# A change to a kernel

A Trainium2 kernel in Tile for eight cores. Each change is traced through the code before it is run; then its result is given, and at the end why.

## The reference

~~~python
import jax, jax.numpy as jnp
from jax import lax
import numpy as np
D_MODEL = 1024
BATCH = 1
SEQ = 1024
DEPTH = 1
CHUNK = 128
GM_GROUPS = 8
GM_WIDTH = 512
GM_GROUP_DIM = GM_WIDTH // GM_GROUPS
N_HEADS = 8
N_KV_HEADS = 2
HEAD_DIM = 64
Q_PER_KV = N_HEADS // N_KV_HEADS
Q_WIDTH = N_HEADS * HEAD_DIM
KV_WIDTH = N_KV_HEADS * HEAD_DIM
WINDOW = 128
BLOCK = 128
N_BRANCH = 2
D_FF = ((-(-8 * D_MODEL // 3) + 255) // 256) * 256
IN_WIDTH = 2 * GM_WIDTH + Q_WIDTH + 2 * KV_WIDTH + N_BRANCH * D_MODEL
N_MOD = 6
EPS = 1e-6
NEG_INF = -1e30
kernel_name = "hybrid_gmlp_swa_alibi_adaln_encoder"
def rmsnorm(x, gain):
    xf = x.astype(jnp.float32)
    y = xf * lax.rsqrt(jnp.mean(xf * xf, axis=-1, keepdims=True) + EPS)
    return (y * gain.astype(jnp.float32)).astype(x.dtype)
def alibi_slopes():
    h = jnp.arange(1, N_HEADS + 1, dtype=jnp.float32)
    return jnp.exp2(-8.0 * h / N_HEADS)
def gmlp_branch(u, v, v_gain, w_s, b_s):
    b, s, _ = u.shape
    u = jax.nn.gelu(u)
    v = rmsnorm(jax.nn.gelu(v), v_gain)
    v = v.reshape(b, s // CHUNK, CHUNK, GM_GROUPS, GM_GROUP_DIM)
    mixed = jnp.einsum('gts,bnsgc->bntgc', w_s, v) + b_s.T[None, None, :, :, None]
    return u * mixed.reshape(b, s, GM_WIDTH)
def window_attention_branch(q, k, v, q_gain, k_gain, sink):
    b, s, _ = q.shape
    nb = s // BLOCK
    q = rmsnorm(q.reshape(b, s, N_HEADS, HEAD_DIM), q_gain)
    k = rmsnorm(k.reshape(b, s, N_KV_HEADS, HEAD_DIM), k_gain)
    v = v.reshape(b, s, N_KV_HEADS, HEAD_DIM)
    qb = q.reshape(b, nb, BLOCK, N_KV_HEADS, Q_PER_KV, HEAD_DIM)
    def band(t):
        tp = jnp.pad(t, ((0, 0), (BLOCK, BLOCK), (0, 0), (0, 0)))
        tp = tp.reshape(b, nb + 2, BLOCK, N_KV_HEADS, HEAD_DIM)
        return jnp.concatenate([tp[:, :-2], tp[:, 1:-1], tp[:, 2:]], axis=2)
    kb, vb = band(k), band(v)
    logits = jnp.einsum('bnqkgd,bnskd->bnkgqs', qb, kb).astype(jnp.float32) * (HEAD_DIM ** -0.5)
    qi = jnp.arange(BLOCK)[:, None]
    kj = jnp.arange(3 * BLOCK)[None, :]
    dist = jnp.abs(kj - BLOCK - qi)
    kpos = jnp.arange(nb)[:, None] * BLOCK - BLOCK + jnp.arange(3 * BLOCK)[None, :]
    valid = (dist <= WINDOW)[None] & ((kpos >= 0) & (kpos < s))[:, None, :]
    slopes = alibi_slopes().reshape(N_KV_HEADS, Q_PER_KV)
    bias = -slopes[:, :, None, None] * dist.astype(jnp.float32)[None, None]
    logits = jnp.where(valid[None, :, None, None], logits + bias[None, None], NEG_INF)
    sink_logit = jnp.broadcast_to(
        sink.astype(jnp.float32).reshape(1, 1, N_KV_HEADS, Q_PER_KV, 1, 1),
        logits.shape[:-1] + (1,))
    probs = jax.nn.softmax(jnp.concatenate([logits, sink_logit], axis=-1), axis=-1)[..., :-1]
    out = jnp.einsum('bnkgqs,bnskd->bnqkgd', probs.astype(vb.dtype), vb)
    return out.reshape(b, s, Q_WIDTH)
def hybrid_layer(x, c, w_ada, b_ada, norm1_g, w_in, gm_v_g, gm_w_s, gm_b_s,
                 q_norm_g, k_norm_g, attn_sink, w_a, w_b, w_o, norm2_g,
                 w_ffn_in, w_ffn_out):
    mod = jax.nn.silu(c) @ w_ada + b_ada
    sh1, sc1, gt1, sh2, sc2, gt2 = jnp.split(mod[:, None, :], N_MOD, axis=-1)
    h = rmsnorm(x, norm1_g) * (1.0 + sc1) + sh1
    z = h @ w_in
    cuts = np.cumsum([GM_WIDTH, GM_WIDTH, Q_WIDTH, KV_WIDTH, KV_WIDTH, D_MODEL]).tolist()
    u, v, q, k, va, gate_a, gate_b = jnp.split(z, cuts, axis=-1)
    a_out = gmlp_branch(u, v, gm_v_g, gm_w_s, gm_b_s) @ w_a
    b_out = window_attention_branch(q, k, va, q_norm_g, k_norm_g, attn_sink) @ w_b
    merged = jax.nn.sigmoid(gate_a) * a_out + jax.nn.sigmoid(gate_b) * b_out
    x = x + gt1 * (merged @ w_o)
    h2 = rmsnorm(x, norm2_g) * (1.0 + sc2) + sh2
    f_gate, f_up = jnp.split(h2 @ w_ffn_in, 2, axis=-1)
    x = x + gt2 * ((jax.nn.silu(f_gate) * f_up) @ w_ffn_out)
    return x
def setup_float32(seed: int = 0) -> dict:
    key = jax.random.key(0)
    ks = jax.random.split(key, 20)
    f32 = jnp.float32
    def nrm(k, shape, scale):
        return jax.random.normal(k, shape, f32) * scale
    def gain(k, shape):
        return 1.0 + 0.02 * jax.random.normal(k, shape, f32)
    L, D = DEPTH, D_MODEL
    return {
        "x": nrm(ks[0], (BATCH, SEQ, D), 1.0),
        "c": nrm(ks[1], (BATCH, D), 1.0),
        "w_ada": nrm(ks[2], (L, D, N_MOD * D), 0.5 * D ** -0.5),
        "b_ada": nrm(ks[3], (L, N_MOD * D), 0.02),
        "norm1_g": gain(ks[4], (L, D)),
        "w_in": nrm(ks[5], (L, D, IN_WIDTH), D ** -0.5),
        "gm_v_g": gain(ks[6], (L, GM_WIDTH)),
        "gm_w_s": nrm(ks[7], (L, GM_GROUPS, CHUNK, CHUNK), CHUNK ** -0.5),
        "gm_b_s": gain(ks[8], (L, GM_GROUPS, CHUNK)),
        "q_norm_g": gain(ks[9], (L, HEAD_DIM)),
        "k_norm_g": gain(ks[10], (L, HEAD_DIM)),
        "attn_sink": nrm(ks[11], (L, N_HEADS), 0.5),
        "w_a": nrm(ks[12], (L, GM_WIDTH, D), GM_WIDTH ** -0.5),
        "w_b": nrm(ks[13], (L, Q_WIDTH, D), Q_WIDTH ** -0.5),
        "w_o": nrm(ks[14], (L, D, D), D ** -0.5),
        "norm2_g": gain(ks[15], (L, D)),
        "w_ffn_in": nrm(ks[16], (L, D, 2 * D_FF), D ** -0.5),
        "w_ffn_out": nrm(ks[17], (L, D_FF, D), D_FF ** -0.5),
    }
def reference_float32(x, c, w_ada, b_ada, norm1_g, w_in, gm_v_g, gm_w_s, gm_b_s,
              q_norm_g, k_norm_g, attn_sink, w_a, w_b, w_o, norm2_g,
              w_ffn_in, w_ffn_out):
    for l in range(DEPTH):
        x = hybrid_layer(x, c, w_ada[l], b_ada[l], norm1_g[l], w_in[l], gm_v_g[l],
                         gm_w_s[l], gm_b_s[l], q_norm_g[l], k_norm_g[l], attn_sink[l],
                         w_a[l], w_b[l], w_o[l], norm2_g[l], w_ffn_in[l], w_ffn_out[l])
    return x
_drawn_inputs = setup_float32
def setup_float32(seed=0):
    import zlib
    import numpy as np
    out = dict(_drawn_inputs(seed))
    spreads = {}
    factors = {'b_ada': 2.792,
     'norm1_g': 8.0,
     'gm_v_g': 8.0,
     'gm_b_s': 8.0,
     'q_norm_g': 8.0,
     'k_norm_g': 8.0,
     'attn_sink': 8.0,
     'norm2_g': 8.0}
    for name, (base, spread) in spreads.items():
        noise = np.random.default_rng([zlib.crc32(name.encode()), seed]).standard_normal(out[name].shape)
        drawn = base * np.exp(spread * noise) if base else spread * noise
        out[name] = __import__('jax').numpy.asarray(drawn.astype(out[name].dtype))
    for name, factor in factors.items():
        out[name] = (out[name] * factor).astype(out[name].dtype)
    return out
def setup_inputs():
    return {k: jnp.asarray(v).astype(jnp.bfloat16) for k, v in setup_float32(0).items()}
def reference(**inputs):
    out = reference_float32(**{k: v.astype(jnp.float32) for k, v in inputs.items()})
    return jax.tree.map(lambda v: v.astype(jnp.bfloat16), out)
~~~

## The kernel

This version passes the check below. Parts that the changes do not touch are left out, as marked.

~~~python
import numpy as np
import ml_dtypes
import concourse.bass as bass
import concourse.tile as tile
from concourse import mybir
from concourse.masks import make_identity
from concourse.replica_groups import logical_to_physical_core_id as l2p
from concourse.libnrt import get_dma_mask_from_physical, CoreAddress
F32 = mybir.dt.float32
BF = mybir.dt.bfloat16
ALU = mybir.AluOpType
AF = mybir.ActivationFunctionType
ET = mybir.EngineType
MUL, ADD, MIN, POW = ALU.mult, ALU.add, ALU.min, ALU.pow
EPS = 1e-6
NFT = 11
SPLIT = (1, 1, 1, 2)
PIECES = ((0, 0, 256), (0, 256, 256), (1, 0, 256), (1, 256, 256))
def input_shard_spec():
    return {
        "x": (None, ("core_a", "core_b"), None),
        "c": (None, ("core_a", "core_b", "hbm")),
        "w_ada": (None, ("core_a", "core_b", "hbm"), None),
        "gm_v_g": (None, "hbm"),
        "gm_w_s": (None, "hbm", None, None),
        "gm_b_s": (None, "hbm", None),
        "attn_sink": (None, "hbm"),
        "w_a": (None, None, "hbm"),
        "w_b": (None, None, "hbm"),
        "w_o": (None, "hbm", None),
        "w_ffn_out": (None, "hbm", None),
    }
def route(arm, dst_rank):
    base = arm.logical - arm.logical % 8
    to = l2p(base + dst_rank, arm.node_id_4)
    a = CoreAddress.from_physical(to)
    return dict(pid=a.pnc, routing_id=a.rid, dma_engine_mask=get_dma_mask_from_physical(arm.pa.phys, to))
def bias_table():
    tab = np.zeros((8, 128, 768), np.float32)
# ... lines 40 to 51 left out
def kernel(tc, ins, outs):
    nc = tc.nc
    V, S, G, PE, SP = nc.vector, nc.scalar, nc.gpsimd, nc.tensor, nc.sync
# ... lines 55 to 57 left out
    def after(d, other):
        tc.add_manual_dep(d.ins, other.ins.name, mybir.DependencyInfo(mybir.DependencyClass.Sync, mybir.DependencyReason.DATA), reason="queue depth")
    def load(dst, src, depth=3, dep=None):
        d = SP.dma_start(out=dst, in_=src)
        if dep is not None:
            after(d, dep)
        elif depth and len(loads) >= depth:
            after(d, loads[-depth])
        loads.append(d)
        return d
    def small(dst, src):
        SP.dma_start(out=dst, in_=src)
    with tc.sbuf_pool(name="sb", bufs=1) as sb, tc.sbuf_pool(name="wk", bufs=2) as wk, \
            tc.psum_pool(name="ps", bufs=8) as pp, \
            tc.manual_schedule(engines={ET.PE, ET.DVE, ET.Activation, ET.Pool, ET.SP}):
        def T(name, shape, dt=BF, on=None):
            return sb.tile(shape, dt, name=name, tag=on or name)
        def bank(shape, dt=F32):
            return pp.tile(shape, dt, name="bank", tag="bank")
        cs = T("cs", [128, 1]); ada1 = T("ada1", [128, 2048]); ada2 = T("ada2", [128, 4096])
        xs = T("xs", [128, 2, 1024])
        wqkv = T("wqkv", [128, 8, 384]); wv = T("wv", [128, 8, 256]); wu = T("wu", [128, 8, 256])
        wga = T("wga", [128, 8, 512]); wgb = T("wgb", [128, 8, 512])
        ws = T("ws", [128, 4, 128]); wsT = T("wsT", [128, 4, 128])
        base = T("base", [128, 768]); bias = T("bias", [128, 4, 768])
        wa = T("wa", [128, 4, 512]); wb = T("wb", [128, 4, 512]); wo = T("wo", [128, 4, 1024])
        wfi = [T(f"wfi{c}", [128, 2, 8, 512]) for c in range(2)]
        wfos = []
        pack = T("pack", [64, 128]); packq = T("packq", [2, 128]); sink = T("sink", [128, 4]); vgain = T("vgain", [128, 256])
        bsb = T("bsb", [128, 2, 128])
        all1 = T("all1", [128, 8, 16], F32); all2 = T("all2", [128, 8, 32], F32)
        kv = T("kv", [128, 4, 192])
        svx = T("svx", [128, 2], F32); svr = T("svr", [128, 2], F32)
        ina = T("ina", [128, 2, 2, 128]); inb = T("inb", [128, 2, 2, 128])
        inar = T("inar", [128, 2, 2, 128]); inbr = T("inbr", [128, 2, 2, 128])
        prx = T("prx", [128, 2, 8, 128])
        erx = T("erx", [128, 2, 512])
        gat = [T(f"gat{q}", [128, 8, n]) for q, (blk, c0, n) in enumerate(PIECES)]
        xT = T("xT", [128, 2, 8, 128]); hT = T("hT", [128, 8, 256])
        w_ada = ins["w_ada"][0]
        small(cs[:], ins["c"][0, :].unsqueeze(1))
        S.dma_start(out=xs[:, 0, :], in_=ins["x"][0, 0:128, :])
        S.dma_start(out=ada1[:], in_=w_ada[:, 0:2048])
        S.dma_start(out=xs[:, 1, :], in_=ins["x"][0, 128:256, :])
        rows = [(pack[0:48, :], ins["b_ada"][0, :].rearrange("(k p) -> k p", p=128))]
        for i, nm in enumerate(("norm1_g", "norm2_g")):
            rows.append((pack[48 + 8 * i:56 + 8 * i, :], ins[nm][0, :].rearrange("(k p) -> k p", p=128)))
        late = []
        for i, nm in enumerate(("q_norm_g", "k_norm_g")):
            late.append((packq[i:i + 1, :].rearrange("p (d n) -> p d n", d=2), ins[nm][0:1, :].unsqueeze(1).to_broadcast([1, 2, 64])))
        late.append((sink[:], ins["attn_sink"][0, :].partition_broadcast(128)))
        pid = SP.partition_id()
        h = pid % 2
        w_in = ins["w_in"][0].rearrange("(k p) n -> p k n", p=128)
        load(wqkv[:, 0:4, 0:256], w_in[:, 0:4, bass.ds(1024 + h * 256, 256)], depth=0)
        def load_kv(k0, dep=None):
            for j in (0, 1):
                load(wqkv[:, k0:k0 + 4, 256 + j * 64:320 + j * 64], w_in[:, k0:k0 + 4, bass.ds(1536 + j * 128 + h * 64, 64)], depth=0, dep=dep)
        load_kv(0)
        warm = T("warm", [128, 512])
# ... lines 118 to 123 left out
        V.memset(oneb[:], 1.0)
        nhalf = T("nhalf", [128, 12], F32)
        V.memset(nhalf[:], -0.5)
        idf = T("idf", [128, 128], F32); idb = T("idb", [128, 128])
        make_identity(nc, idf[:])
        for dst, src in rows:
            G.dma_start(out=dst, in_=src)
        V.tensor_copy(idb[:], idf[:])
        tiny = T("tiny", [128, 1], F32)
        S.activation(tiny[:], nhalf[:, 0:1], AF.Gelu_apprx_tanh)
        wt = bank([128, 512])
        def heat(n):
            for _ in range(n):
                PE.matmul(wt[:], warm[:, 0:128], warm[:], start=True, stop=True)
        heat(8)
        with tc.collective(replica_groups=[list(range(8))], sems=20,
                           shared_outs=[t[:] for t in (all1, all2, svr, inar, inbr, prx, erx, *gat)] + [kv[:, 0, :], kv[:, 3, :]]) as cc:
            sem = list(cc.sems)
            hp = G.partition_id() % 2
            hq = PE.partition_id() % 2
            nsem = [0]
            def newsem():
                nsem[0] += 1
                return sem[nsem[0] - 1]
            def p2p(*pairs, wait=True):
                ss = [newsem() for _ in pairs]
                for arm in tc.SwitchCoreId([ET.Pool], n=128):
                    for (dst, src), s in zip(pairs, ss):
                        cc.remote_dma(dst, src, remote_sem=s, **route(arm, arm.logical % 8 ^ 1))
                def got():
                    for (dst, src), s in zip(pairs, ss):
                        cc.wait_inc(s, 16, acquire=[dst])
                return got() if wait else got
            def hops(arm, src_rank):
                return bin(get_dma_mask_from_physical(l2p(arm.logical - arm.logical % 8 + src_rank, arm.node_id_4), arm.pa.phys)).count("1")
            th = T("th", [128, 1], F32); thc = T("thc", [128, 1], F32); cb = T("cb", [128, 1])
            S.activation(th[:], cs[:], AF.Tanh, scale=0.5)
            V.tensor_scalar(thc[:], th[:], 0.5, 0.5, MUL, ADD)
            V.tensor_tensor(cb[:], thc[:], cs[:], MUL)
            xh = T("xh", [128, 2, 1024])
            ss = T("ssx", [128, 2, 2], F32); sm = T("smx", [128, 2], F32); rs = T("rsx", [128, 2], F32)
            def sumsq(i):
                S.activation(xh[:, i, 0:512], xs[:, i, 0:512], AF.Square, scale=1.0 / 32, accum_out=ss[:, i, 0:1])
                V.tensor_tensor_reduce(xh[:, i, 512:1024], xs[:, i, 512:1024], xs[:, i, 512:1024], 1.0 / 1024, EPS, MUL, ADD, accum_out=ss[:, i, 1:2])
            def rstd(i):
                V.tensor_tensor(sm[:, i:i + 1], ss[:, i, 0:1], ss[:, i, 1:2], ADD)
                G.tensor_tensor(rs[:, i:i + 1], sm[:, i:i + 1], nhalf[:, 0:1], POW)
            xr = [bank([128, 8, 128], BF) for _ in range(2)]
            xp = [bank([128, 8, 128], BF) for _ in range(2)]
            def xtrans(dst, src, i):
                for k in range(8):
                    PE.transpose(dst[i][:, k, :], src[:, i, k * 128:k * 128 + 128], idb[:])
            def gemv(w, n):
                m = bank([128, n])
                for j in range(n):
                    PE.matmul(m[:, j:j + 1], w[:, j * 128:j * 128 + 128], cb[:], start=True, stop=True)
                return m
            def spread(m, every, n, name):
                part = T("gm" + name, [128, n], F32)
                d = V.tensor_copy(part[:], m[:])
                sm_ = newsem()
                inc = cc.remote_dma_broadcast_einops(every[:], part[:], remote_sem=sm_, repeat="R p f -> S p R f")
                return d, lambda: cc.wait_inc(sm_, inc, acquire=[every[:]])
            def gather_mod(every, n, bias_, name):
                t = T("md" + name, [128, n], F32)
                V.tensor_reduce(t[:], every[:].rearrange("p r f -> p f r"), mybir.AxisListType.X, ADD)
                V.tensor_tensor(t[:], t[:], bias_, ADD)
                return t
            def xnorm(i):
                V.tensor_scalar(xh[:, i, :], xs[:, i, :], rs[:, i:i + 1], None, MUL)
            sumsq(0)
            rstd(0)
            xtrans(xr, xs, 0)
            xnorm(0)
            m1 = gemv(ada1, 16)
            sent1, got1 = spread(m1, all1, 16, "1")
            sumsq(1)
            for dst, src in late:
                S.dma_start(out=dst, in_=src)
            rstd(1)
            xtrans(xp, xh, 0)
            xtrans(xr, xs, 1)
            pk = bank([128, 64], BF)
            PE.transpose(pk[:], pack[:], idb[0:64, 0:64])
            vec = T("vec", [128, 64], F32)
            V.tensor_copy(vec[:], pk[:])
            for c in (8, 32):
                V.tensor_scalar(vec[:, c:c + 8], vec[:, c:c + 8], 1.0, None, ADD)
            got1()
            load(wqkv[:, 4:8, 0:256], w_in[:, 4:8, bass.ds(1024 + h * 256, 256)], dep=sent1)
            load_kv(4)
            load(base[:], tab[bass.ds(pid * 128, 128), :], depth=0)
            load(wv[:, 0:4, :], w_in[:, 0:4, bass.ds(512 + h * 256, 256)], depth=0)
            load(wv[:, 4:8, :], w_in[:, 4:8, bass.ds(512 + h * 256, 256)])
            load(wu[:, 0:4, :], w_in[:, 0:4, bass.ds(h * 256, 256)])
            load(wu[:, 4:8, :], w_in[:, 4:8, bass.ds(h * 256, 256)])
            smalls = []
            smalls.append((vgain[:], ins["gm_v_g"][0, :].partition_broadcast(128)))
            for par in (0, 1):
                smalls.append((bsb[par * 64:par * 64 + 64, :, :], ins["gm_b_s"][0].rearrange("(gp par) t -> par gp t", par=2)[par].partition_broadcast(64)))
            for w, col in ((wga, 1792), (wgb, 2816)):
                for k0 in (0, 2, 4, 6):
                    load(w[:, k0:k0 + 2, :], w_in[:, k0:k0 + 2, bass.ds(col + h * 512, 512)])
                    if smalls:
                        small(*smalls.pop(0))
                if w is wga:
                    load(ws[:], ins["gm_w_s"][0].rearrange("g t s -> t g s"))
            for k in range(0, 4096, 1024):
                load(ada2[:, k:k + 1024], w_ada[:, 2048 + k:3072 + k])
            for w, nm in ((wa, "w_a"), (wb, "w_b")):
                r = ins[nm][0]
                load(w[:, 0:2, :], r[bass.ds(h * 256, 256), :].rearrange("(k p) n -> p k n", p=128))
                load(w[:, 2:4, :], r[bass.ds(256 - h * 256, 256), :].rearrange("(k p) n -> p k n", p=128))
            for k in range(4):
                load(wo[:, k, :], ins["w_o"][0, k * 128:k * 128 + 128, :])
            w_fi = ins["w_ffn_in"][0].rearrange("(k p) n -> p k n", p=128)
            fi = lambda gu, c: w_fi[:, :, bass.ds(h * 1408 + gu * 2816 + c * 512, 512 if c < 2 else 384)]
            def load_fi(c):
                for k0 in (0, 2, 4, 6):
                    for gu in (0, 1):
                        load(wfi[c][:, gu, k0:k0 + 2, :], fi(gu, c)[:, k0:k0 + 2, :])
            def load_fi2():
                for gu, on in enumerate(("ada2", "wqkv")):
                    w = T(f"wfi2{gu}", [128, 8, 384], on=on)
                    wfi2.append(w)
                    for k0, k1 in ((0, 3), (3, 6), (6, 8)):
                        load(w[:, k0:k1, :], fi(gu, 2)[:, k0:k1, :])
            wfi2 = []
            def load_fo():
                places = ((0, 2, "xs"), (2, 2, "xh"), (4, 2, "ada1"), (6, 2, "wv"), (8, 2, "wu"), (10, 1, "hT"))
                ws_ = [T(f"wfo{f0}", [128, nf, 1024], on=on) for f0, nf, on in places]
                for c0, off in ((512, 512 - h * 512), (0, h * 512)):
                    for w, (f0, nf, on) in zip(ws_, places):
                        src = ins["w_ffn_out"][0, f0 * 128:(f0 + nf) * 128, :].rearrange("(f p) n -> p f n", p=128)
                        load(w[:, :, c0:c0 + 512], src[:, :, bass.ds(off, 512)])
                for w, (f0, nf, on) in zip(ws_, places):
                    wfos.extend(w[:, f, :] for f in range(nf))
            load_fi(0)
            load_fi(1)
            md1 = gather_mod(all1, 16, vec[:, 0:16], "1")
            sh1 = md1[:, 0:8]
            a1 = T("a1", [128, 8], F32)
            V.tensor_tensor(a1[:], md1[:, 8:16], vec[:, 48:56], MUL)
            xnorm(1)
            heat(2)
            xtrans(xp, xh, 1)
            for k in range(8):
                for i in range(2):
                    if i == 0:
                        V.tensor_scalar(hT[:, k, 0:128], xp[0][:, k, :], a1[:, k:k + 1], sh1[:, k:k + 1], MUL, ADD)
                    else:
                        S.activation(hT[:, k, 128:256], xp[1][:, k, :], AF.Identity, bias=sh1[:, k:k + 1], scale=a1[:, k:k + 1])
            A = [bank([128, 384]) for _ in range(2)]
            VP = bank([128, 2, 256])
            def z_mm(out_, k, i, w):
                PE.matmul(out_, hT[:, k, i * 128:i * 128 + 128], w, start=k == 0, stop=k == 7)
            for k, i in [(0, 0), (1, 0)] + [(k + 2 * (1 - i), i) for k in range(6) for i in (1, 0)] + [(6, 1), (7, 1)]:
                z_mm(A[i][:], k, i, wqkv[:, k, :])
            uT = T("uT", [128, 2, 256])
            up = bank([128, 2, 256])
            qk = T("qk", [128, 2, 6, 64])
            ssk = T("ssk", [128, 2], F32); rk = T("rk", [128, 2], F32)
            ssq = T("ssq", [128, 2, 4], F32); rq = T("rq", [128, 2, 4], F32)
            gv = T("gv", [128, 2, 256]); vh = T("vh", [128, 2, 256])
            sqk = wk.tile([128, 2, 64], F32, name="sqk", bufs=1)
            sqq = [wk.tile([128, 4, 64], F32, name="sqq") for _ in range(2)]
            for i in range(2):
                S.activation(sqk[:, i, :], A[i][:, 256:320], AF.Square, scale=0.125, accum_out=ssk[:, i:i + 1])
            for i in range(2):
                S.activation(sqq[i][:], A[i][:, 0:256], AF.Square, scale=0.125)
            for i in range(2):
                S.activation(kv[:, 1 + i, 128:192], A[i][:, 320:384], AF.Copy)
            for j in range(4):
                V.tensor_scalar(bias[:, j, :], base[:], 2.0 ** -(j + 1), None, MUL)
# ... lines 298 to 329 left out
            for arm in tc.SwitchCoreId([ET.Pool], n=128):
                r = arm.logical % 8
                cc.remote_dma(kv[:, 3, :], kv[:, 1, :], remote_sem=sh, **route(arm, (r + 6) % 8))
                cc.remote_dma(kv[:, 0, :], kv[:, 2, :], remote_sem=sh, **route(arm, (r + 2) % 8))
                cc.wait_inc(sh, hops(arm, (r + 6) % 8) + hops(arm, (r + 2) % 8), acquire=[kv[:, 0, :], kv[:, 3, :]])
            S.activation(gv[:], VP[:], AF.Gelu_apprx_tanh)
            def vss(i):
                V.tensor_tensor_reduce(vh[:, i, :], gv[:, i, :], gv[:, i, :], 1.0, 0.0, MUL, ADD, accum_out=svx[:, i:i + 1])
            qT = T("qT", [128, 2, 2, 128])
            tq = bank([128, 2, 2, 128], BF)
            def qmul(i):
                V.tensor_tensor(qk[:, i, 0:4, :], A[i][:, 0:256].rearrange("p (a b) -> p a b", b=64), rq[:, i, :].unsqueeze(2).to_broadcast([128, 4, 64]), MUL)
            def qtrans(i):
                for hh in range(2):
                    PE.transpose(tq[:, i, hh, :], qk[:, i, 2 * hh:2 * hh + 2, :].rearrange("p a b -> p (a b)"), idb[:])
            def qevac(i):
                V.tensor_scalar(qT[:, i, :, :], tq[:, i, :, :], gqk[:, 0:1], None, MUL)
# ... lines 347 to 354 left out
            vss(1)
            got_sv = p2p((svr[:], svx[:]), wait=False)
            qmul(1)
            S.activation(uT[:], up[:], AF.Gelu_apprx_tanh)
# ... lines 359 to 361 left out
            def gate_mm(s, blk, gp=None, ts=range(4)):
                w = (wga, wgb)[s]
                gp = gp or bank([128, 4, 128])
                for t in ts:
                    for k in range(8):
                        PE.matmul(gp[:, t, :], w[:, k, t * 128:t * 128 + 128], hT[:, k, blk * 128:blk * 128 + 128], start=k == 0, stop=k == 7)
                return gp
            def gate(s, blk, gp=None, t0=0):
                S.activation(tg[s][:, blk, t0:4, :], (gp or gate_mm(s, blk))[:, t0:4, :], AF.Tanh, scale=0.5)
# ... lines 371 to 375 left out
            def logit(i, j):
                L = bank([128, 384])
                p0 = (j % 2) * 64
                PE.matmul(L[:], qT[p0:p0 + 64, i, j // 2, :], kv[p0:p0 + 64, i:i + 3, 0:128], start=True, stop=True)
                Ls[i, j] = L
            def smax(i, j):
                V.tensor_tensor_reduce(l2[j][:, 0:384], Ls[i, j][:], bias[:, j, i * 384:i * 384 + 384], 1.0, nsink[:, j:j + 1], ADD, MIN, accum_out=mn[:, i, j:j + 1])
                S.activation(pr[:, i, j, :], l2[j][:], AF.Exp, bias=mn[:, i, j:j + 1], scale=-1.0, accum_out=den[:, i, j:j + 1])
            def sdiv(i, j):
                V.reciprocal(rd[:, i, j:j + 1], den[:, i, j:j + 1])
                V.tensor_scalar(pr[:, i, j, 0:384], pr[:, i, j, 0:384], rd[:, i, j:j + 1], None, MUL)
            def ptrans(i):
                tps = []
                for hh in range(2):
                    tp = bank([128, 2, 3, 128], BF)
                    for jj in range(2):
                        for kb in range(3):
                            PE.transpose(tp[:, jj, kb, :], pr[:, i, 2 * hh + jj, kb * 128:kb * 128 + 128], idb[:])
                    tps.append(tp)
                return tps
            def pevac(i, hh, tps, eng):
                dst = pT[:, i, :, 2 * hh:2 * hh + 2, :].rearrange("p k j q -> p j k q")
                if eng is V:
                    V.tensor_copy(dst, tps[hh][:])
                else:
                    S.activation(dst, tps[hh][:], AF.Copy)
            def av_mm(i):
                O = bank([128, 2, 128])
                for par in range(2):
                    for kb in range(3):
                        PE.matmul(O[par * 64:par * 64 + 64, :, :], kv[:, i + kb, 128:192], pT[:, i, kb, par::2, :], start=kb == 0, stop=kb == 2)
                return O
            def av_send(i, O):
                V.tensor_copy(inb[:, i, :, :], O[:])
                return p2p((inbr[:, i, :, :], inb[:, i, :, :]), wait=False)
            ma = T("ma", [128, 2, 4, 128])
            mT = T("mT", [128, 2, 4, 128])
            def merge_mm(s, blk, t0, n):
                w, own, rcv = ((wa, ina, inar), (wb, inb, inbr))[s]
                ab = bank([128, n, 128])
                for t in range(n):
                    for k in range(4):
                        rhs = own[:, blk, k, :] if k < 2 else rcv[:, blk, k - 2, :]
                        PE.matmul(ab[:, t, :], w[:, k, (t0 + t) * 128:(t0 + t + 1) * 128], rhs, start=k == 0, stop=k == 3)
                return ab
            def merge_v(s, blk, t0, n, ab):
                dst = (ma, mT)[s][:, blk, t0:t0 + n, :]
                V.scalar_tensor_tensor(dst, tg[s][:, blk, t0:t0 + n, :], 1.0, ab[:], ADD, MUL)
                if s == 1:
                    V.tensor_tensor(dst, dst, ma[:, blk, t0:t0 + n, :], ADD)
            def merge(s, blk):
                n = 4 if s == 0 else 2
                for t0 in range(0, 4, n):
                    merge_v(s, blk, t0, n, merge_mm(s, blk, t0, n))
# ... lines 430 to 449 left out
            M = bank([128, 2, 2, 128])
# ... lines 451 to 456 left out
            mix = wk.tile([128, 2, 2, 128], F32, name="mix", bufs=1)
# ... lines 458 to 461 left out
            sdiv(0, 1)
            got_ina = p2p((inar[:], ina[:]), wait=False)
            sdiv(0, 2)
            sdiv(0, 3)
# ... lines 466 to 480 left out
            O = av_mm(0)
# ... lines 482 to 494 left out
            O = av_mm(1)
# ... lines 496 to 513 left out
            def wout(blk):
                po = [bank([128, 4, 128]) for _ in range(2)]
                for k0 in (0, 2):
                    for half in range(2):
                        for d in range(4):
                            for k in (k0, k0 + 1):
                                PE.matmul(po[half][:, d, :], wo[:, k, (half * 4 + d) * 128:(half * 4 + d + 1) * 128], mT[:, blk, k, :], start=k == 0 and d == 0, stop=k == 3 and d == 3)
                return po
            def wpost(blk, po):
                V.tensor_tensor(ptx[:, blk, 0:4, :], po[0][:], gt1h[:, 0:4].unsqueeze(2).to_broadcast([128, 4, 128]), MUL)
                for d in range(4, 8):
                    S.activation(ptx[:, blk, d, :], po[1][:, d - 4, :], AF.Copy, scale=gt1h[:, d:d + 1])
                p2p(*[(prx[:, blk, hf * 4:hf * 4 + 4, :], ptx[:, blk, hf * 4:hf * 4 + 4, :]) for hf in range(2)])
            rst = [T(f"rst{b}", [128, 128], F32) for b in range(2)]
            sq1s = []
            lo, hi = slice(0, 4), slice(4, 8)
            def xadd(blk, sl):
                V.tensor_tensor(x1[:, blk, sl, :], ptx[:, blk, sl, :], xT[:, blk, sl, :], ADD)
            def xsum(blk, sl):
                V.tensor_tensor(x1[:, blk, sl, :], x1[:, blk, sl, :], prx[:, blk, sl, :], ADD)
            def xa_s(blk):
                for d in range(4, 8):
                    S.activation(xa[:, blk, d, 0:128], x1[:, blk, d, :], AF.Copy, scale=a2[:, d:d + 1])
            def xa_v(blk):
                V.tensor_tensor(xa[:, blk, lo, 0:128], x1[:, blk, lo, :], a2[:, lo].unsqueeze(2).to_broadcast([128, 4, 128]), MUL)
            def square(blk):
                sq1 = wk.tile([128, 8, 128], BF, name="sq1")
                sq1s.append(sq1)
                S.activation(sq1[:], x1[:, blk, :, :], AF.Square)
            def own_cols(blk):
                G.tensor_copy(x1b[:, blk, :, :], x1[:, blk, bass.ds(hp * 4, 4), :])
            def stats(blk):
                st = bank([128, 1])
                for d in range(8):
                    PE.matmul(st[:], sq1s[blk][:, d, :], ones[:], start=d == 0, stop=d == 7)
                ms = wk.tile([128, 1], F32, name="ms2"); r2 = wk.tile([128, 1], F32, name="r2")
                V.tensor_scalar(ms[:], st[:], 1.0 / 1024, EPS, MUL, ADD)
                G.tensor_tensor(r2[:], ms[:], nhalf[:, 0:1], POW)
                return r2
            def spread_rows(blk, r2):
                dg = wk.tile([128, 128], F32, name="dg")
                V.tensor_scalar(dg[:], idf[:], r2[:, 0:1], None, MUL)
                rp = bank([128, 128])
                PE.matmul(rp[:], onesf[:], dg[:], start=True, stop=True)
                return rp
            def norm(blk, sl):
                V.tensor_tensor(hx[:, blk, sl, 0:128], xa[:, blk, sl, 0:128], rst[blk][:].unsqueeze(1).to_broadcast([128, 4, 128]), MUL)
            act = T("act", [128, 2, NFT, 128], on="bias")
            def ffn_in(blk, p, raw=False):
                gu = bank([128, 2, 129])
                for s in range(2):
                    w = wfi[p // 4][:, s, :, :] if p < 8 else wfi2[s]
                    for k in range(8):
                        PE.matmul(gu[:, s, :], w[:, k, (p % 4) * 128:(p % 4) * 128 + 128], (xa if raw else hx)[:, blk, k, :], start=k == 0, stop=k == 7)
                return gu
            todo = []
            def finish(keep=0):
                while len(todo) > keep:
                    blk, p, u, bu, sg = todo.pop(0)
                    V.scalar_tensor_tensor(act[:, blk, p, :], u, bu, sg[:], ADD, MUL)
            def ffn_act(blk, p, gu, raw=False):
                bg = wk.tile([128, 1], F32, name="bg", bufs=4)
                sg = wk.tile([128, 128], F32, name="sg", bufs=4)
                V.tensor_copy(bg[:], gu[:, 0, 128:129])
                g, u = gu[:, 0, 0:128], gu[:, 1, 0:128]
                if raw:
                    gr = wk.tile([128, 2, 128], F32, name="gr", bufs=3)
                    V.tensor_tensor(gr[:], gu[:, :, 0:128], rst[blk][:].unsqueeze(1).to_broadcast([128, 2, 128]), MUL)
                    g, u = gr[:, 0, :], gr[:, 1, :]
                S.activation(sg[:], g, AF.Silu, bias=bg[:, 0:1])
                todo.append((blk, p, u, gu[:, 1, 128:129], sg))
                finish(1)
            def residual(blk):
                tx = bank([128, 4, 128], BF)
                for d in range(4):
                    PE.transpose(tx[:, d, :], x1b[:, blk, d, :], idb[:])
                S.activation(x1t[:, blk, :], tx[:].rearrange("p a b -> p (a b)"), AF.Copy)
            def mm(blk, c0, n):
                op = bank([128, n])
                for f in range(NFT):
                    PE.matmul(op[:], act[:, blk, f, :], wfos[f][:, bass.ds(hq * 0 + c0, n)], start=f == 0, stop=f == NFT - 1)
                return op
            def ffn_out_other(blk):
                for c0 in (0, 256):
                    op = mm(blk, 512 + c0, 256)
                    S.activation(etx[:, blk, c0:c0 + 256], op[:], AF.Copy)
                    p2p((erx[:, blk, c0:c0 + 256], etx[:, blk, c0:c0 + 256]))
            def ffn_out_own(blk):
                bs = wk.tile([128, 512], F32, name="bs", bufs=1)
                for q, (b, c0, n) in enumerate(PIECES):
                    if b != blk:
                        continue
                    sl = slice(c0, c0 + n)
                    V.tensor_tensor(bs[:, sl], erx[:, blk, sl], gt2[:, sl], MUL)
                    V.tensor_tensor(bs[:, sl], bs[:, sl], x1t[:, blk, sl], ADD)
                    w = n // SPLIT[q]
                    for c in range(0, n, w):
                        op = mm(blk, c0 + c, w)
                        tm = wk.tile([128, 256], F32, name="tm")
                        V.tensor_tensor(tm[:, 0:w], op[:], gt2[:, c0 + c:c0 + c + w], MUL)
                        V.tensor_tensor(gat[q][:, 0, c:c + w], tm[:, 0:w], bs[:, c0 + c:c0 + c + w], ADD)
                mine = [(q, newsem()) for q, (b, c0, n) in enumerate(PIECES) if b == blk]
                for arm in tc.SwitchCoreId([ET.Pool], n=128):
                    r = arm.logical % 8
                    for q, s in mine:
                        if r:
                            w = PIECES[q][2] // SPLIT[q]
                            for c in range(0, PIECES[q][2], w):
                                cc.remote_dma(gat[q][:, r, c:c + w], gat[q][:, 0, c:c + w], remote_sem=s, **route(arm, 0))
                        else:
                            cc.wait_inc(s, SPLIT[q] * sum(hops(arm, o) for o in range(1, 8)), acquire=[gat[q][:, 1:8, :]])
                for q, s in mine:
                    b, c0, n = PIECES[q]
                    dst = out[0].rearrange("(a b p) (hh c) -> b p a hh c", b=2, p=128, hh=2)[blk][:, :, :, c0:c0 + n]
                    src = gat[q][:].rearrange("p (a hh) c -> p a hh c", hh=2)
                    for hh in range(2):
                        SP.dma_start(out=dst[:, :, hh, :], in_=src[:, :, hh, :], cond=pid < 1)
            wpost(0, wout(0))
            merge_v(1, 1, 0, 2, merge_mm(1, 1, 0, 2))
            xadd(0, lo)
            gate(1, 1, gate_mm(1, 1, gp11, (2, 3)), 2)
            S.activation(tiny[:], nhalf[:, 0:1], AF.Silu)
            xadd(0, hi)
            merge_v(1, 1, 2, 2, merge_mm(1, 1, 2, 2))
            xsum(0, hi)
            xa_s(0)
# ... lines 640 to 643 left out
            own_cols(0)
            x1t = T("x1t", [128, 2, 512], on="tga")
            etx = T("etx", [128, 2, 512], on="tgb")
            gt2 = T("gt2", [128, 512], F32, on="mT")
            gd = T("gd", [128, 4, 128], on="base")
            xadd(1, lo)
            raw = {}
# ... lines 651 to 657 left out
            xa_s(1)
            S.activation(rst[0][:], rp[:], AF.Copy)
            xsum(1, lo)
            xa_v(1)
            square(1)
            raw[0, 3] = ffn_in(0, 3, True)
            residual(0)
            own_cols(1)
            for p in (0, 1):
                raw[1, p] = ffn_in(1, p, True)
            for p in (0, 1, 2):
                ffn_act(0, p, raw[0, p], True)
            r2 = stats(1)
            norm(0, lo)
            raw[1, 2] = ffn_in(1, 2, True)
            raw[1, 3] = ffn_in(1, 3, True)
            rp = spread_rows(1, r2)
            S.activation(rst[1][:], rp[:], AF.Copy)
            norm(0, hi)
            ffn_act(0, 3, raw[0, 3], True)
            G.tensor_copy(gsel[:], md2[:, bass.ds(hp * 4 + 24, 4)])
            for p in range(4):
                ffn_act(1, p, raw[1, p], True)
                ffn_act(0, p + 4, ffn_in(0, p + 4))
                if p == 1:
                    norm(1, lo)
                    norm(1, hi)
            for p in range(4, 8):
                ffn_act(1, p, ffn_in(1, p))
                V.tensor_scalar(gd[:, p - 4, :], idb[:], gsel[:, p - 4:p - 3], None, MUL)
            residual(1)
            for p in range(8, NFT):
                ffn_act(0, p, ffn_in(0, p))
            gb = bank([128, 4, 128])
            PE.matmul(gb[:], oneb[:], gd[:], start=True, stop=True)
            S.activation(gt2[:], gb[:].rearrange("p a b -> p (a b)"), AF.Copy)
            gu = ffn_in(1, 8)
            finish()
# ... lines 696 to 704 left out
~~~

## The check

Each version is built for the chip and then run in the instruction-level simulator with its race detector on. The run must end, and the outputs must be finite and agree with the reference within bounds. A version can fail by a data race, a semaphore race, a deadlock, NaN or inf, wrong values, a read of memory that it has not written, or a refusal by the build. The simulator fills memory that was never written with NaN and refuses most reads of bytes that still belong to an earlier tile. Tile gives a tile its slot at its first write; tiles of one tag take their slots in the order in which the code first writes them, while other ready work may be reordered; a deadlock over slots is found when the kernel is built. The race detector takes semaphore waits and drains, with what follows from them, as order. Queue order serves between TensorE's matmuls and transposes, except in the row-tile case below; on another engine it does not order a compute instruction's write after an earlier compute instruction's read, whatever the distance. It also counts as data races, when nothing orders them, two engines on one PSUM bank and 32-partition quadrant, reads included; two matmuls from different row tiles of one tiling mode into one bank and quadrant; and two Pool instructions in which different Q7 cores both read or both write the same 16 partitions, the cores being counted from each operand's start partition. A wait on an engine's compute instruction covers its earlier compute instructions. Most reads of SBUF or PSUM bytes last written under another tensor's name are refused, padding included.

## Change 1, to the kernel above

~~~diff
--- before.py
+++ after.py
@@ -14,8 +14,7 @@
 MUL, ADD, MIN, POW = ALU.mult, ALU.add, ALU.min, ALU.pow
 EPS = 1e-6
 NFT = 11
-SPLIT = (1, 1, 1, 2)
-PIECES = ((0, 0, 256), (0, 256, 256), (1, 0, 256), (1, 256, 256))
+PIECES = ((0, 0, 2), (0, 2, 2), (1, 0, 1), (1, 1, 1), (1, 2, 1), (1, 3, 1))
 def input_shard_spec():
     return {
         "x": (None, ("core_a", "core_b"), None),
@@ -92,7 +91,7 @@
         inar = T("inar", [128, 2, 2, 128]); inbr = T("inbr", [128, 2, 2, 128])
         prx = T("prx", [128, 2, 8, 128])
         erx = T("erx", [128, 2, 512])
-        gat = [T(f"gat{q}", [128, 8, n]) for q, (blk, c0, n) in enumerate(PIECES)]
+        gat = [T(f"gat{q}", [128, 4, n, 2, 128]) for q, (blk, g0, n) in enumerate(PIECES)]
         xT = T("xT", [128, 2, 8, 128]); hT = T("hT", [128, 8, 256])
         w_ada = ins["w_ada"][0]
         small(cs[:], ins["c"][0, :].unsqueeze(1))
@@ -136,7 +135,7 @@
             for _ in range(n):
                 PE.matmul(wt[:], warm[:, 0:128], warm[:], start=True, stop=True)
         heat(8)
-        with tc.collective(replica_groups=[list(range(8))], sems=20,
+        with tc.collective(replica_groups=[list(range(8))], sems=22,
                            shared_outs=[t[:] for t in (all1, all2, svr, inar, inbr, prx, erx, *gat)] + [kv[:, 0, :], kv[:, 3, :]]) as cc:
             sem = list(cc.sems)
             hp = G.partition_id() % 2
@@ -169,12 +168,14 @@
                 V.tensor_tensor(sm[:, i:i + 1], ss[:, i, 0:1], ss[:, i, 1:2], ADD)
                 G.tensor_tensor(rs[:, i:i + 1], sm[:, i:i + 1], nhalf[:, 0:1], POW)
             xr = [bank([128, 8, 128], BF) for _ in range(2)]
-            xp = [bank([128, 8, 128], BF) for _ in range(2)]
+            xp = bank([128, 8, 128], BF)
+            xq = [bank([128, 4, 128]) for _ in range(2)]
+            dgx = T("dgx", [128, 128])
             def xtrans(dst, src, i):
                 for k in range(8):
-                    PE.transpose(dst[i][:, k, :], src[:, i, k * 128:k * 128 + 128], idb[:])
-            def gemv(w, n):
-                m = bank([128, n])
+                    PE.transpose(dst[:, k, :], src[:, i, k * 128:k * 128 + 128], idb[:])
+            def gemv(w, n, m=None):
+                m = m or bank([128, n])
                 for j in range(n):
                     PE.matmul(m[:, j:j + 1], w[:, j * 128:j * 128 + 128], cb[:], start=True, stop=True)
                 return m
@@ -193,19 +194,20 @@
                 V.tensor_scalar(xh[:, i, :], xs[:, i, :], rs[:, i:i + 1], None, MUL)
             sumsq(0)
             rstd(0)
-            xtrans(xr, xs, 0)
+            xtrans(xr[0], xs, 0)
             xnorm(0)
-            m1 = gemv(ada1, 16)
+            m1 = gemv(ada1, 16, wt[:, 0:16])
             sent1, got1 = spread(m1, all1, 16, "1")
             sumsq(1)
             for dst, src in late:
                 S.dma_start(out=dst, in_=src)
-            rstd(1)
+            vec = T("vec", [128, 64], F32)
+            V.tensor_tensor(sm[:, 1:2], ss[:, 1, 0:1], ss[:, 1, 1:2], ADD)
+            G.tensor_tensor(rs[:, 1:2], sm[:, 1:2], nhalf[:, 0:1], POW)
             xtrans(xp, xh, 0)
-            xtrans(xr, xs, 1)
             pk = bank([128, 64], BF)
             PE.transpose(pk[:], pack[:], idb[0:64, 0:64])
-            vec = T("vec", [128, 64], F32)
+            xtrans(xr[1], xs, 1)
             V.tensor_copy(vec[:], pk[:])
             for c in (8, 32):
                 V.tensor_scalar(vec[:, c:c + 8], vec[:, c:c + 8], 1.0, None, ADD)
@@ -251,28 +253,29 @@
             wfi2 = []
             def load_fo():
                 places = ((0, 2, "xs"), (2, 2, "xh"), (4, 2, "ada1"), (6, 2, "wv"), (8, 2, "wu"), (10, 1, "hT"))
-                ws_ = [T(f"wfo{f0}", [128, nf, 1024], on=on) for f0, nf, on in places]
-                for c0, off in ((512, 512 - h * 512), (0, h * 512)):
-                    for w, (f0, nf, on) in zip(ws_, places):
-                        src = ins["w_ffn_out"][0, f0 * 128:(f0 + nf) * 128, :].rearrange("(f p) n -> p f n", p=128)
-                        load(w[:, :, c0:c0 + 512], src[:, :, bass.ds(off, 512)])
-                for w, (f0, nf, on) in zip(ws_, places):
-                    wfos.extend(w[:, f, :] for f in range(nf))
+                for half in range(2):
+                    for i, (f0, nf, on) in enumerate(places):
+                        if half == 0:
+                            w = T(f"wfo{f0}", [128, 2, nf, 512], on=on)
+                            wfos.extend((w, f) for f in range(nf))
+                        w = wfos[f0][0]
+                        src = ins["w_ffn_out"][0, f0 * 128:(f0 + nf) * 128, half * 512:half * 512 + 512]
+                        load(w[:, half, :, :], src.rearrange("(f p) n -> p f n", p=128))
             load_fi(0)
             load_fi(1)
+            V.tensor_scalar(dgx[:], idb[:], rs[:, 1:2], None, MUL)
             md1 = gather_mod(all1, 16, vec[:, 0:16], "1")
             sh1 = md1[:, 0:8]
             a1 = T("a1", [128, 8], F32)
             V.tensor_tensor(a1[:], md1[:, 8:16], vec[:, 48:56], MUL)
-            xnorm(1)
             heat(2)
-            xtrans(xp, xh, 1)
             for k in range(8):
-                for i in range(2):
-                    if i == 0:
-                        V.tensor_scalar(hT[:, k, 0:128], xp[0][:, k, :], a1[:, k:k + 1], sh1[:, k:k + 1], MUL, ADD)
-                    else:
-                        S.activation(hT[:, k, 128:256], xp[1][:, k, :], AF.Identity, bias=sh1[:, k:k + 1], scale=a1[:, k:k + 1])
+                PE.matmul(xq[k // 4][:, k % 4, :], xs[:, 1, k * 128:k * 128 + 128], dgx[:], start=True, stop=True)
+            for k in range(8):
+                V.tensor_scalar(hT[:, k, 0:128], xp[:, k, :], a1[:, k:k + 1], sh1[:, k:k + 1], MUL, ADD)
+                if k < 7:
+                    S.activation(hT[:, k, 128:256], xq[k // 4][:, k % 4, :], AF.Identity, bias=sh1[:, k:k + 1], scale=a1[:, k:k + 1])
+            V.tensor_scalar(hT[:, 7, 128:256], xq[1][:, 3, :], a1[:, 7:8], sh1[:, 7:8], MUL, ADD)
             A = [bank([128, 384]) for _ in range(2)]
             VP = bank([128, 2, 256])
             def z_mm(out_, k, i, w):
@@ -541,7 +544,7 @@
                 sq1s.append(sq1)
                 S.activation(sq1[:], x1[:, blk, :, :], AF.Square)
             def own_cols(blk):
-                G.tensor_copy(x1b[:, blk, :, :], x1[:, blk, bass.ds(hp * 4, 4), :])
+                G.tensor_copy(x1b[:, blk, :, :].unsqueeze(1), x1[:, blk, :, :].rearrange("p (g hh) t -> p hh g t", hh=2)[:, bass.ds(hp, 1), :, :])
             def stats(blk):
                 st = bank([128, 1])
                 for d in range(8):
@@ -588,46 +591,40 @@
                 for d in range(4):
                     PE.transpose(tx[:, d, :], x1b[:, blk, d, :], idb[:])
                 S.activation(x1t[:, blk, :], tx[:].rearrange("p a b -> p (a b)"), AF.Copy)
-            def mm(blk, c0, n):
-                op = bank([128, n])
+            def mm(blk, g0, n, side, add=None):
+                op = bank([128, n * 128])
                 for f in range(NFT):
-                    PE.matmul(op[:], act[:, blk, f, :], wfos[f][:, bass.ds(hq * 0 + c0, n)], start=f == 0, stop=f == NFT - 1)
+                    w, j = wfos[f]
+                    cols = w[:, g0 // 2, j, :].rearrange("p (g hh c) -> p hh g c", g=2, hh=2)[:, bass.ds(side, 1), g0 % 2:g0 % 2 + n, :]
+                    PE.matmul(op[:], act[:, blk, f, :], cols, start=f == 0, stop=f == NFT - 1 and add is None)
+                if add is not None:
+                    PE.matmul(op[:], idb[:], add, start=False, stop=True)
                 return op
             def ffn_out_other(blk):
-                for c0 in (0, 256):
-                    op = mm(blk, 512 + c0, 256)
-                    S.activation(etx[:, blk, c0:c0 + 256], op[:], AF.Copy)
-                    p2p((erx[:, blk, c0:c0 + 256], etx[:, blk, c0:c0 + 256]))
+                for g0 in (0, 2):
+                    op = mm(blk, g0, 2, 1 - hq)
+                    sl = slice(g0 * 128, g0 * 128 + 256)
+                    S.activation(etx[:, blk, sl], op[:], AF.Copy)
+                    p2p((erx[:, blk, sl], etx[:, blk, sl]))
             def ffn_out_own(blk):
-                bs = wk.tile([128, 512], F32, name="bs", bufs=1)
-                for q, (b, c0, n) in enumerate(PIECES):
-                    if b != blk:
-                        continue
-                    sl = slice(c0, c0 + n)
-                    V.tensor_tensor(bs[:, sl], erx[:, blk, sl], gt2[:, sl], MUL)
-                    V.tensor_tensor(bs[:, sl], bs[:, sl], x1t[:, blk, sl], ADD)
-                    w = n // SPLIT[q]
-                    for c in range(0, n, w):
-                        op = mm(blk, c0 + c, w)
-                        tm = wk.tile([128, 256], F32, name="tm")
-                        V.tensor_tensor(tm[:, 0:w], op[:], gt2[:, c0 + c:c0 + c + w], MUL)
-                        V.tensor_tensor(gat[q][:, 0, c:c + w], tm[:, 0:w], bs[:, c0 + c:c0 + c + w], ADD)
-                mine = [(q, newsem()) for q, (b, c0, n) in enumerate(PIECES) if b == blk]
+                mine = [(q, newsem(), g0, n) for q, (b, g0, n) in enumerate(PIECES) if b == blk]
+                for q, s, g0, n in mine:
+                    sl = slice(g0 * 128, (g0 + n) * 128)
+                    op = mm(blk, g0, n, hq, erx[:, blk, sl])
+                    tm = wk.tile([128, 256], F32, name="tm")
+                    V.tensor_tensor(tm[:, 0:n * 128], op[:], gt2[:, sl], MUL)
+                    V.tensor_tensor(gat[q][:, 0, :, 0, :], tm[:, 0:n * 128].rearrange("p (g c) -> p g c", c=128), x1t[:, blk, sl].rearrange("p (g c) -> p g c", c=128), ADD)
                 for arm in tc.SwitchCoreId([ET.Pool], n=128):
                     r = arm.logical % 8
-                    for q, s in mine:
+                    for q, s, g0, n in mine:
                         if r:
-                            w = PIECES[q][2] // SPLIT[q]
-                            for c in range(0, PIECES[q][2], w):
-                                cc.remote_dma(gat[q][:, r, c:c + w], gat[q][:, 0, c:c + w], remote_sem=s, **route(arm, 0))
+                            for j in range(n):
+                                cc.remote_dma(gat[q][:, r // 2, j, r % 2, :], gat[q][:, 0, j, 0, :], remote_sem=s, **route(arm, 0))
                         else:
-                            cc.wait_inc(s, SPLIT[q] * sum(hops(arm, o) for o in range(1, 8)), acquire=[gat[q][:, 1:8, :]])
-                for q, s in mine:
-                    b, c0, n = PIECES[q]
-                    dst = out[0].rearrange("(a b p) (hh c) -> b p a hh c", b=2, p=128, hh=2)[blk][:, :, :, c0:c0 + n]
-                    src = gat[q][:].rearrange("p (a hh) c -> p a hh c", hh=2)
-                    for hh in range(2):
-                        SP.dma_start(out=dst[:, :, hh, :], in_=src[:, :, hh, :], cond=pid < 1)
+                            cc.wait_inc(s, n * sum(hops(arm, o) for o in range(1, 8)), acquire=[gat[q][:]])
+                for q, s, g0, n in mine:
+                    dst = out[0].rearrange("(a b p) c -> b p a c", b=2, p=128)[blk][:, :, g0 * 256:(g0 + n) * 256]
+                    SP.dma_start(out=dst, in_=gat[q][:].rearrange("p a j hh c -> p a (j hh c)"), cond=pid < 1)
             wpost(0, wout(0))
             merge_v(1, 1, 0, 2, merge_mm(1, 1, 0, 2))
             xadd(0, lo)
@@ -675,7 +672,7 @@
             S.activation(rst[1][:], rp[:], AF.Copy)
             norm(0, hi)
             ffn_act(0, 3, raw[0, 3], True)
-            G.tensor_copy(gsel[:], md2[:, bass.ds(hp * 4 + 24, 4)])
+            G.tensor_copy(gsel[:].unsqueeze(1), md2[:, 24:32].rearrange("p (g hh) -> p hh g", hh=2)[:, bass.ds(hp, 1), :])
             for p in range(4):
                 ffn_act(1, p, raw[1, p], True)
                 ffn_act(0, p + 4, ffn_in(0, p + 4))
~~~

### Trace

1. Hunks in order.
 - `SPLIT` goes; `PIECES` becomes six `(blk, g0, n)` entries.
 - `gat[q]` becomes `[128, 4, n, 2, 128]`.
 - `sems` goes from 20 to 22.
 - `xp` becomes one bank; `xq` (two fp32 banks) and `dgx` (SBUF) are new; `gemv` may write into a given AP; `xtrans` takes a single tile.
 - `m1` goes into `wt[:, 0:16]`; `rstd(1)` is inlined; `pk` comes before `xr[1]`.
 - `load_fo` lays tiles out as `[128, 2, nf, 512]`, and `wfos` holds pairs.
 - Block 1 of `hT` comes from a matmul with `dgx`.
 - `own_cols`, `mm`, `ffn_out_other`, `ffn_out_own` and `gsel` move from contiguous 512-column halves to interleaved 128-column chunks.

2. Pieces and space. Old `gat`: 4 × 8·256·2 = 16384 B. New: 4·2·2·128·2 = 4096 B for two pieces and 2048 B for four, 16384 B again. `dgx` adds 256 B and `bs` (2048 B) is gone. The `wfo` tiles keep 2·nf·512 = nf·1024 elements. Space closes.

3. Semaphores. Printed `newsem` users: two spreads, `sh`, `got_sv`, `got_ina`, two `av_send`, four from `wpost` (two pairs × two blocks), four from `ffn_out_other`, and the pieces. The second spread and `sh` are in unprinted lines. Two more pieces need two more semaphores, and 20 + 2 = 22. Each piece has its own.

4. `gemv` into `wt`. Does `heat` overwrite `m1` before it is copied? `spread` issues `V.tensor_copy(part[:], m[:])` on `wt[:, 0:16]`; the next printed writer is `heat(2)`, later in the code, a tracked write after read on the same tile. The earlier `heat(8)` is on the same TensorE queue. `m or bank(...)` tests an AP; a `[128, 16]` AP has no evident reason to be false.

5. PSUM slots in first-write order: `wt`, `xr[0]`, `xp`, `pk`, `xr[1]`, `xq[0]`, `xq[1]`, `A[0]`: eight. `A[1]` is the ninth and needs a release. `pk` is read by `V.tensor_copy(vec[:], pk[:])`, ahead of the `hT` work on VectorE, and nothing in that copy depends on `A`. `VP` and `up` can then use `xp` or the `xq` banks, whose readers all make `hT`, which `A` needs anyway. Before, `wt`, `m1`, `pk` and the two `xp` tiles were the five that died here; now it is `wt`, `pk`, `xp` and the two `xq`. The number still held is equal, so no cycle arises.

6. `dgx`. Who writes `rs[:, 1:2]`? `G.tensor_tensor(rs[:, 1:2], ...)`, issued before `got1()`, so Pool does not need the remote data first. VectorE writes `dgx` before the matmuls read it. Result: out[d, t] = Σp xs[p, d]·dgx[p, t] = x[t, d]·rs[t], the transposed normalized block. Both operands are bf16, the output fp32, each k is its own start/stop. A later `start=True` in the bank clears bits, not data, as the Trainium skill's PSUM page states. Rounding rs to bf16 costs about 2^-9 relative, comparable to the bf16 `xh` it replaces.

7. Bank conflict on `xq[1]`? ScalarE reads k = 4, 5, 6 and VectorE reads k = 7 of one bank. The collision rule includes two reads. Both are within one PSUM tensor, and the bank-level tracker serializes any same-bank pair of two engines: VectorE waits for ScalarE's k = 6. All eight matmuls precede the readers in the code. `hT[:, 7, 128:256]` is written exactly once. No block of `hT` is left unwritten.

8. `xh[:, 1, :]` loses `xnorm(1)`, but its only printed reader, `xtrans(xp, xh, 1)`, went too. `xs` is now read later, by the `xq` matmuls; `wfo0` on tag `xs` waits for its release.

9. `load_fo`. First trip: half 0, f0 = 0, `wfos` gains (w,0),(w,1); `wfos[0][0]` is that tile. Middle: f0 = 4 finds index 4. Last: f0 = 10, one entry, index 10. In half 1 the same indices are used. Source columns half·512 to +512 match `w[:, half, :, :]`. All bytes of each `wfo` are loaded.

10. `mm` indices. g0=0, n=2: half 0, groups 0–1. g0=1, n=1: half 0, `1:2`. g0=3: half 1, `1:2`. The operand is `[128, 1, n, 128]` against `[128, n*128]`; `logit` already pairs a `[64, 3, 128]` moving operand with a flat 384-column bank. `bass.ds(side, 1)` with side `hq` or `1 - hq` stays in 0..1; subtraction from a constant is used in `512 - h * 512`. The free size is at most 256 fp32, within a bank.

11. The `add` term. With `add` given, `stop` moves to the identity matmul: idb.T @ erx = erx, accumulated with `start=False` onto columns that the group wrote. Has `erx` arrived? `p2p` in `ffn_out_other` waits with `acquire=[dst]` on the same slice, so TensorE waits on Pool. Neither partner's send depends on its own receive in that p2p, so no cross-core cycle follows. (op + erx)·gt2 + x1t equals the old sum.

12. Column ownership. The core sends side `1 - hq` of groups g0, g0+1 into slice g0·128; the partner, whose own side that is, adds the same slice. `own_cols` takes chunks 2g + hp, and `gsel` takes `md2` column 24 + 2g + hp. `gd`, `gt2` and `x1t` then index by g. All agree with global column g·256 + side·128 + c. Both Pool copies start at partition 0 and take the dynamic offset in a free dimension only, in SBUF.

13. Gather. Rank r sends `gat[q][:, 0, j, 0, :]` to (r//2, j, r%2). Rank 1 lands at (0, j, 1), rank 6 at (3, j, 0), rank 7 at (3, j, 1). Rank 0 keeps (0, j, 0). No overlap. Increments: n DMAs from each sender, and the wait is n × Σ hops; for n=2 twice the sum, as the old split piece did.

14. `acquire=[gat[q][:]]` now also covers the local slot. Can it hide VectorE's write from the output DMA? VectorE's `tensor_tensor` into slot (0, :, 0, :) comes earlier in the code, so the Pool acquire is ordered after it, and the SP DMA after the acquire. The order is transitive. The wait does not delay the senders, which do not run that arm.

15. Output. Row (a b p) with a = r//2, columns g0·256 to (g0+n)·256 as (j hh c): exactly `gat`'s order. Both sides are `[128, 4, n*256]`. Six pieces cover both blocks and all four groups.

16. Weighing. No fault was found. The riskiest new accesses are the dynamic `cols` operand on TensorE and the widened acquire. The first closes on the range of `hq` and the shapes in `mm`, the second on VectorE's write preceding the wait in `ffn_out_own`. The calls in the left-out tail are not visible. Forecast: the version passes.

Verdict before the run: it passes the check (chance of passing: 77 in 100).

### Result

The version passed the check.

## Why change 1 passed

A near version gave wrong values:

~~~text
AssertionError: relative error 7.134283e-01 > 2e-2
assert 0.7134282758005738 < 0.02
~~~

From that version to this one (the hunks that bear on the fault; 7 others are left out):

~~~diff
--- before.py
+++ after.py
@@ -252,26 +254,27 @@
             def load_fo():
                 places = ((0, 2, "xs"), (2, 2, "xh"), (4, 2, "ada1"), (6, 2, "wv"), (8, 2, "wu"), (10, 1, "hT"))
-                ws_ = [T(f"wfo{f0}", [128, nf, 1024], on=on) for f0, nf, on in places]
-                for c0, off in ((512, 512 - h * 512), (0, h * 512)):
-                    for w, (f0, nf, on) in zip(ws_, places):
-                        src = ins["w_ffn_out"][0, f0 * 128:(f0 + nf) * 128, :].rearrange("(f p) n -> p f n", p=128)
-                        load(w[:, :, c0:c0 + 512], src[:, :, bass.ds(off, 512)])
-                for w, (f0, nf, on) in zip(ws_, places):
-                    wfos.extend(w[:, f, :] for f in range(nf))
+                for half in range(2):
+                    for i, (f0, nf, on) in enumerate(places):
+                        if half == 0:
+                            w = T(f"wfo{f0}", [128, 2, nf, 512], on=on)
+                            wfos.extend((w, f) for f in range(nf))
+                        w = wfos[f0][0]
+                        src = ins["w_ffn_out"][0, f0 * 128:(f0 + nf) * 128, half * 512:half * 512 + 512]
+                        load(w[:, half, :, :], src.rearrange("(f p) n -> p f n", p=128))
             load_fi(0)
             load_fi(1)
+            V.tensor_scalar(dgx[:], idb[:], rs[:, 1:2], None, MUL)
             md1 = gather_mod(all1, 16, vec[:, 0:16], "1")
             sh1 = md1[:, 0:8]
             a1 = T("a1", [128, 8], F32)
             V.tensor_tensor(a1[:], md1[:, 8:16], vec[:, 48:56], MUL)
-            xnorm(1)
             heat(2)
-            xtrans(xp, xh, 1)
             for k in range(8):
-                for i in range(2):
-                    if i == 0:
-                        V.tensor_scalar(hT[:, k, 0:128], xp[0][:, k, :], a1[:, k:k + 1], sh1[:, k:k + 1], MUL, ADD)
-                    else:
-                        S.activation(hT[:, k, 128:256], xp[1][:, k, :], AF.Identity, bias=sh1[:, k:k + 1], scale=a1[:, k:k + 1])
+                PE.matmul(xq[k // 4][:, k % 4, :], xs[:, 1, k * 128:k * 128 + 128], dgx[:], start=True, stop=True)
+            for k in range(8):
+                V.tensor_scalar(hT[:, k, 0:128], xp[:, k, :], a1[:, k:k + 1], sh1[:, k:k + 1], MUL, ADD)
+                if k < 7:
+                    S.activation(hT[:, k, 128:256], xq[k // 4][:, k % 4, :], AF.Identity, bias=sh1[:, k:k + 1], scale=a1[:, k:k + 1])
+            V.tensor_scalar(hT[:, 7, 128:256], xq[1][:, 3, :], a1[:, 7:8], sh1[:, 7:8], MUL, ADD)
             A = [bank([128, 384]) for _ in range(2)]
             VP = bank([128, 2, 256])
@@ -589,44 +592,38 @@
                     PE.transpose(tx[:, d, :], x1b[:, blk, d, :], idb[:])
                 S.activation(x1t[:, blk, :], tx[:].rearrange("p a b -> p (a b)"), AF.Copy)
-            def mm(blk, c0, n):
-                op = bank([128, n])
+            def mm(blk, g0, n, side, add=None):
+                op = bank([128, n * 128])
                 for f in range(NFT):
-                    PE.matmul(op[:], act[:, blk, f, :], wfos[f][:, bass.ds(hq * 128 + min(c0, 640), n)], start=f == 0, stop=f == NFT - 1)
+                    w, j = wfos[f]
+                    cols = w[:, g0 // 2, j, :].rearrange("p (g hh c) -> p hh g c", g=2, hh=2)[:, bass.ds(side, 1), g0 % 2:g0 % 2 + n, :]
+                    PE.matmul(op[:], act[:, blk, f, :], cols, start=f == 0, stop=f == NFT - 1 and add is None)
+                if add is not None:
+                    PE.matmul(op[:], idb[:], add, start=False, stop=True)
                 return op
             def ffn_out_other(blk):
-                for c0 in (0, 256):
-                    op = mm(blk, 512 + c0, 256)
-                    S.activation(etx[:, blk, c0:c0 + 256], op[:], AF.Copy)
-                    p2p((erx[:, blk, c0:c0 + 256], etx[:, blk, c0:c0 + 256]))
+                for g0 in (0, 2):
+                    op = mm(blk, g0, 2, 1 - hq)
+                    sl = slice(g0 * 128, g0 * 128 + 256)
+                    S.activation(etx[:, blk, sl], op[:], AF.Copy)
+                    p2p((erx[:, blk, sl], etx[:, blk, sl]))
             def ffn_out_own(blk):
-                bs = wk.tile([128, 512], F32, name="bs", bufs=1)
-                for q, (b, c0, n) in enumerate(PIECES):
-                    if b != blk:
-                        continue
-                    sl = slice(c0, c0 + n)
-                    V.tensor_tensor(bs[:, sl], erx[:, blk, sl], gt2[:, sl], MUL)
-                    V.tensor_tensor(bs[:, sl], bs[:, sl], x1t[:, blk, sl], ADD)
-                    w = n // SPLIT[q]
-                    for c in range(0, n, w):
-                        op = mm(blk, c0 + c, w)
-                        tm = wk.tile([128, 256], F32, name="tm")
-                        V.tensor_tensor(tm[:, 0:w], op[:], gt2[:, c0 + c:c0 + c + w], MUL)
-                        V.tensor_tensor(gat[q][:, 0, c:c + w], tm[:, 0:w], bs[:, c0 + c:c0 + c + w], ADD)
-                mine = [(q, newsem()) for q, (b, c0, n) in enumerate(PIECES) if b == blk]
+                mine = [(q, newsem(), g0, n) for q, (b, g0, n) in enumerate(PIECES) if b == blk]
+                for q, s, g0, n in mine:
+                    sl = slice(g0 * 128, (g0 + n) * 128)
+                    op = mm(blk, g0, n, hq, erx[:, blk, sl])
+                    tm = wk.tile([128, 256], F32, name="tm")
+                    V.tensor_tensor(tm[:, 0:n * 128], op[:], gt2[:, sl], MUL)
+                    V.tensor_tensor(gat[q][:, 0, :, 0, :], tm[:, 0:n * 128].rearrange("p (g c) -> p g c", c=128), x1t[:, blk, sl].rearrange("p (g c) -> p g c", c=128), ADD)
                 for arm in tc.SwitchCoreId([ET.Pool], n=128):
                     r = arm.logical % 8
-                    for q, s in mine:
+                    for q, s, g0, n in mine:
                         if r:
-                            w = PIECES[q][2] // SPLIT[q]
-                            for c in range(0, PIECES[q][2], w):
-                                cc.remote_dma(gat[q][:, r, c:c + w], gat[q][:, 0, c:c + w], remote_sem=s, **route(arm, 0))
+                            for j in range(n):
+                                cc.remote_dma(gat[q][:, r // 2, j, r % 2, :], gat[q][:, 0, j, 0, :], remote_sem=s, **route(arm, 0))
                         else:
-                            cc.wait_inc(s, SPLIT[q] * sum(hops(arm, o) for o in range(1, 8)), acquire=[gat[q][:, 1:8, :]])
-                for q, s in mine:
-                    b, c0, n = PIECES[q]
-                    dst = out[0].rearrange("(a b p) (hh c) -> b p a hh c", b=2, p=128, hh=2)[blk][:, :, :, c0:c0 + n]
-                    src = gat[q][:].rearrange("p (a hh) c -> p a hh c", hh=2)
-                    for hh in range(2):
-                        SP.dma_start(out=dst[:, :, hh, :], in_=src[:, :, hh, :], cond=pid < 1)
+                            cc.wait_inc(s, n * sum(hops(arm, o) for o in range(1, 8)), acquire=[gat[q][:]])
+                for q, s, g0, n in mine:
+                    dst = out[0].rearrange("(a b p) c -> b p a c", b=2, p=128)[blk][:, :, g0 * 256:(g0 + n) * 256]
+                    SP.dma_start(out=dst, in_=gat[q][:].rearrange("p a j hh c -> p a (j hh c)"), cond=pid < 1)
             wpost(0, wout(0))
             merge_v(1, 1, 0, 2, merge_mm(1, 1, 0, 2))
~~~

The near version went wrong in its choice of `w_ffn_out` columns. Three things must name the same 128-column chunk: the layout that `load_fo` writes, the slice that `mm` takes, and the destination of the result.

In the passing version `w[:, half, :, :]` holds global columns in order. `cols` takes `bass.ds(side, 1)` of `p hh g c`, so group g, side s is column g·256 + s·128. `own_cols` and `gsel` use the same 2g + hp chunks, and the output DMA stores `(j hh c)`.

The near version kept the older layout, own half at 0 to 511 and the other at 512 to 1023, but sliced at `hq * 128 + min(c0, 640)`. With `hq` 0 the second other-side piece has c0 = 768 and starts at 640. With `hq` 1 the own pieces start 128 late (0 becomes 128, 256 becomes 384) and the first other-side piece starts at 640 instead of 512. Each slice stays within 1024 loaded columns, so nothing is refused; finite products of the wrong weights fit `relative error 7.134283e-01 > 2e-2`. The message names no line; these are the lines that explain it. The unmodified kernel passed with `hq * 0 + c0`. The deciding rule, that slice and load layout agree, is in the code.

On a chip. No chip run of this version is shown, and a pass in the simulator leaves that open.

The trace in hindsight. The forecast was right. Steps 10 and 12, with the layout of step 9, decided it: slice, sent side, own chunks and output columns agree.

False: step 11, "TensorE waits on Pool". By default `cc.wait_inc` executes nothing and holds no engine; the matmul that reads `erx` waits for the count itself. Step 14, "the Pool acquire is ordered after it": no Pool wait runs; the SP DMA waits for the count and, as a reader of slot 0, for VectorE's write. Step 16 repeats this in "VectorE's write preceding the wait". Step 6 leans on the same reading in "issued before `got1()`, so Pool does not need the remote data first": `got1()` holds no engine wherever it stands, and Pool is free of the remote data because `rs` does not depend on `all1`. The conclusions survive.

Step 4 guessed that an AP in `m or bank(...)` is not false; the pass alone does not settle that, because a fresh bank would have held the same `m1` values. Step 3 took the second spread and `sh` from left-out lines.

To carry over. When a change re-lays a weight tile and its core-dependent slice together, work out the global column for both core parities and every piece, and compare it with the load, the partner's receive slice and the output columns.
